# A change to a kernel

A Trainium2 kernel in Tile. Each change is traced through the code before it is run; then its result is given, and at the end why.

## The inputs

From the reference program:

~~~python
D_MODEL = 1024
BATCH = 1
SEQ = 512
DEPTH = 1
NSA_HEADS = 8
NSA_KV_GROUPS = 2
NSA_HEAD_DIM = 64
NSA_WIDTH = NSA_HEADS * NSA_HEAD_DIM
NSA_KV_WIDTH = NSA_KV_GROUPS * NSA_HEAD_DIM
CMP_LEN = 32
CMP_STRIDE = 16
CMP_HIDDEN = 256
SEL_BLOCK = 64
SEL_TOPN = 16
WINDOW = 512
Q_BLOCK = 128
ROPE_THETA = 500000.0
ROPE_DIM = NSA_HEAD_DIM // 4
RET_HEADS = 4
RET_QK_DIM = 128
RET_V_DIM = 256
RET_QK_WIDTH = RET_HEADS * RET_QK_DIM
RET_V_WIDTH = RET_HEADS * RET_V_DIM
RET_CHUNK = 128
RET_ROPE_BASE = 10000.0
RMS_EPS = 1e-6
GN_EPS = 1e-6
PROJ_SIZES = (
    NSA_WIDTH,
    NSA_KV_WIDTH,
    NSA_KV_WIDTH,
    NSA_KV_WIDTH,
    NSA_KV_WIDTH,
    NSA_KV_WIDTH,
    NSA_KV_WIDTH,
    NSA_HEADS * 3,
    NSA_WIDTH,
    RET_QK_WIDTH,
    RET_QK_WIDTH,
    RET_V_WIDTH,
    RET_V_WIDTH,
    D_MODEL,
    D_MODEL,
)
PROJ_TOTAL = sum(PROJ_SIZES)
kernel_name = "hybrid_nsa_retention_gated_block"
_drawn_inputs = setup_inputs
def setup_inputs(seed: int = 0) -> dict:
    key = jax.random.key(seed)
    ks = jax.random.split(key, 16)
    f32 = jnp.float32
    nrm = lambda k, shape, fan_in: jax.random.normal(k, shape, f32) * (fan_in ** -0.5)
    cmp_in = CMP_LEN * NSA_HEAD_DIM
    return {
        "x": jax.random.normal(ks[0], (BATCH, SEQ, D_MODEL), f32),
        "norm_pre": 1.0 + 0.05 * jax.random.normal(ks[1], (D_MODEL,), f32),
        "w_in": nrm(ks[2], (D_MODEL, PROJ_TOTAL), D_MODEL),
        "b_nsa_gate": 0.1 * jax.random.normal(ks[3], (NSA_HEADS * 3,), f32),
        "cmp_pe_k": 0.02 * jax.random.normal(ks[4], (CMP_LEN, NSA_HEAD_DIM), f32),
        "cmp_w1_k": nrm(ks[5], (cmp_in, CMP_HIDDEN), cmp_in),
        "cmp_w2_k": nrm(ks[6], (CMP_HIDDEN, NSA_HEAD_DIM), CMP_HIDDEN),
        "cmp_pe_v": 0.02 * jax.random.normal(ks[7], (CMP_LEN, NSA_HEAD_DIM), f32),
        "cmp_w1_v": nrm(ks[8], (cmp_in, CMP_HIDDEN), cmp_in),
        "cmp_w2_v": nrm(ks[9], (CMP_HIDDEN, NSA_HEAD_DIM), CMP_HIDDEN),
        "w_nsa_o": nrm(ks[10], (NSA_WIDTH, D_MODEL), NSA_WIDTH),
        "w_ret_o": nrm(ks[11], (RET_V_WIDTH, D_MODEL), RET_V_WIDTH),
        "w_out": nrm(ks[12], (D_MODEL, D_MODEL), D_MODEL),
        "norm_post": 1.0 + 0.05 * jax.random.normal(ks[13], (D_MODEL,), f32),
    }
def setup_inputs(seed=0):
    import zlib
    import numpy as np
    out = dict(_drawn_inputs(seed))
    spreads = {}
    factors = {'b_nsa_gate': 8.0, 'cmp_pe_k': 64.0, 'cmp_pe_v': 8.0}
    for name, (base, spread) in spreads.items():
        noise = np.random.default_rng([zlib.crc32(name.encode()), seed]).standard_normal(out[name].shape)
        drawn = base * np.exp(spread * noise) if base else spread * noise
        out[name] = __import__('jax').numpy.asarray(drawn.astype(out[name].dtype))
    for name, factor in factors.items():
        out[name] = (out[name] * factor).astype(out[name].dtype)
    return out
~~~

## The kernel

This version passes the check below. Parts that the changes do not touch are left out, as marked.

~~~python
from contextlib import ExitStack
import numpy as np
import concourse.bass as bass
import concourse.tile as tile
from concourse import mybir
from concourse._compat import with_exitstack
from concourse.masks import make_identity
FT = mybir.dt.float32
FR = mybir.dt.float32r
BF = mybir.dt.bfloat16
AF = mybir.ActivationFunctionType
OP = mybir.AluOpType
AX = mybir.AxisListType
PSUM = bass.MemoryType.PSUM
P = 128
SEQ, D = 512, 1024
NT = SEQ // P
KD = D // P
NEG = -3.0e38
GH = [1.0 - 2.0 ** (-5.0 - h) for h in range(4)]
C_Q, C_A, C_C, C_Z = 0, 512, 1024, 1304
C_QR, C_KR, C_VR, C_ZR, C_MA, C_MB = 1816, 2328, 2840, 3864, 4888, 5912
NR, NW = 4, 9
PLAN = (("Z", 0), ("MA", 0), ("ZR", 0), ("QK", 0), ("VR", 0), ("PAIR", 1), ("VR", 1),
        ("MB", 0), ("NO", 0), ("RO", 0), ("MA", 1), ("NO", 1), ("MB", 1), ("RO", 1))
SEVEN = (("MA", 1), ("MB", 1))
MAIN = 9
LAG, PE_LAG = 55.0, 60.0
TAIL = {"act": 110.0, "dve": 82.0, "pool": 45.0}
MARGIN = 50.0
MARGINS = {"tail_m": 250.0, "tail_qk": 250.0, "att_cmp": 0.0, "att_head": 100.0, "tail_q": 0.0, "tail_zr": 0.0, "split_lo": 100.0, "zr_end": 150.0, "tail_z": 400.0, "splitter": 250.0, "qk_end": 250.0, "ret": 20.0, "x_split": 400.0}
SOON = 2
PSOON = 3
ISSUE = 8.0
SLACK = 700.0
WAKE = 7
SIGN, SIGN_LAG = 4, 22000.0
HOLD_C = 1200.0
EARLY = 1300.0
HOLD = 800.0
OSUMS = (1, 0, 0, 0, 1, 0, 0, 0)
FIRST, NEXT, BESIDE = 6, 19, 4000.0
DVE_BIAS = 500
class Order:
    def __init__(self):
        self.now = 0.0
        self.eng = {"act": 0.0, "dve": 0.0, "pool": 0.0, "dma": 0.0}
        self.ring = 500.0
        self.flying = [0.0] * 8
        self.moving = 0.0
        self.port = 0.0
        self.after = 0.0
        self.cos, self.n = [], 0
        self.flags = set()
    def spawn(self, gen, prio):
        self.cos.append([prio, self.n, 0.0, gen])
        self.n += 1
    def need(self, *names):
        return lambda: all(n in self.flags for n in names)
    def pe(self, cost, r=0.0, after=0.0):
        cost += 0.0 if after else self.after
        self.after = after
        self.now = max(self.now, r + LAG) + cost
        return self.now + 170.0
    def begin(self, e, r=0.0, port=False):
        return max(self.eng[e], r + LAG, self.port if port else 0.0)
    def op(self, e, cost, r=0.0, port=False):
        self.eng[e] = self.begin(e, r, port) + cost + ISSUE
        if port:
            self.port = self.eng[e]
        return self.eng[e] + TAIL[e]
    def dma(self, nbytes, r=0.0, n=1):
        for _ in range(n):
            self.ring = max(self.ring, r + LAG, self.flying.pop(0) + LAG) + 475
            self.beside = self.ring < self.moving
            self.eng["dma"] = max(self.eng["dma"], self.ring + 625) + nbytes / n / (190.0 if self.beside else 380.0)
            self.flying.append(self.eng["dma"] + 910 + BESIDE * self.beside)
        return self.flying[-1]
    def sums(self, e, ns):
        self.moving = max(self.moving, e) + ns
    def run(self):
        while self.cos:
            best = None
            for c in sorted(self.cos, key=lambda c: (c[0]() if callable(c[0]) else c[0], c[1])):
                w, e = c[2] if isinstance(c[2], tuple) else (c[2], None)
                if callable(w):
                    if not w():
                        continue
                    w = 0.0
# ... lines 90 to 92 left out
                if w <= self.now:
                    best = c
                    break
                if best is None or w < best_w:
                    best, best_w = c, w
            assert best is not None, f"nothing can be issued {[c[3].__name__ for c in self.cos]} {sorted(self.flags)}"
            if isinstance(best[2], tuple):
                self.now = max(self.now, best[2][0] + LAG, self.eng[best[2][1]] - SLACK)
            elif not callable(best[2]):
                self.now = max(self.now, best[2] + LAG)
            try:
                best[2] = next(best[3])
                if best[2] is None:
                    best[2] = 0.0
            except StopIteration:
                self.cos.remove(best)
class Ring:
    def __init__(self, items, lag=0.0):
        self.free, self.lag = [(0.0, x) for x in items], lag
    def get(self):
        while not self.free:
            yield lambda: bool(self.free)
        r, x = self.free.pop(0)
        yield r + self.lag
        return x
    def put(self, x, r=0.0):
        self.free.append((r, x))
@with_exitstack
def block_kernel(ctx: ExitStack, tc, x, xT, x0s, ws, small, w2s, norm_post, rope_r, dmask, out):
    nc = tc.nc
    V, S, G, T, DMA = nc.vector, nc.scalar, nc.gpsimd, nc.tensor, nc.sync
    sp = ctx.enter_context(tc.tile_pool(name="small", bufs=1))
    cp = ctx.enter_context(tc.tile_pool(name="const", bufs=1))
    wp = ctx.enter_context(tc.tile_pool(name="wts", bufs=1))
    hp_ = ctx.enter_context(tc.tile_pool(name="hT", bufs=1))
    bp = ctx.enter_context(tc.tile_pool(name="big", bufs=1))
    rp = ctx.enter_context(tc.tile_pool(name="raw", bufs=1))
    dp = ctx.enter_context(tc.tile_pool(name="sums", bufs=1, space=bass.MemoryType.DRAM))
    ep = ctx.enter_context(tc.tile_pool(name="end", bufs=1))
    pp = ctx.enter_context(tc.tile_pool(name="ps", bufs=1, space=PSUM))
    ctx.enter_context(tc.manual_schedule())
    arena_l = bp.tile([P, 28 * 256], FT, name="arena_l", tag="low")
    arena_f = bp.tile([P, 14 * 256], FT, name="arena_f")
    arena_r = bp.tile([P, 70 * 256], FR, name="arena_r")
    def at(kb, n, dt=FT):
        o = int(kb * 256)
        if dt == FR:
            return arena_r[:, o:o + n]
        assert o >= 28 * 256 or o + n <= 28 * 256
        return arena_f[:, o - 28 * 256:o - 28 * 256 + n] if o >= 28 * 256 else arena_l[:, o:o + n]
    def f(ap):
        return ap.bitcast(FT)
    banks = [pp.tile([P, 512], FT, name=f"bank{i}") for i in range(8)]
    ACC, PS, PT, PO = (Ring(b, PE_LAG) for b in (banks[0:2], banks[2:4], banks[4:6], banks[6:8]))
    od = Order()
    def size(a):
        n = 1
        for k in a.shape[1:]:
            n *= k
        return n
    def far(a):
        return a.space == PSUM
    def near(*aps):
        return not any(far(a) for a in aps)
    def part(a, ns):
        return ns if far(a) and a.shape[0] < P else 0
    def act_ns(o, i, k=0):
        return 0.833 * size(o) + (51 + part(i, 110) if far(i) else 93) + 93 * k
    def copy_ns(o, i, k=0):
        return (1.042 if far(i) else 0.521) * size(o) + 69 + 61 * k + part(i, 93)
    def lazy(*vals):
        return sum(v is not None and not isinstance(v, (int, float)) for v in vals)
    def act(o, i, func=AF.Copy, r=0.0, **kw):
        S.activation(o, i, func, **kw)
        return od.op("act", act_ns(o, i, lazy(kw.get("bias"), kw.get("scale"))) + (95 if "accum_out" in kw else 0), r)
    def cp_any(o, i, r=0.0):
        cd = copy_ns(o, i)
        if od.begin("act", r) + act_ns(o, i) <= od.begin("dve", r, near(i)) + cd + DVE_BIAS:
            return act(o, i, r=r)
        V.tensor_copy(o, i)
        return od.op("dve", cd, r, near(i))
    def tt(o, a, b, op, r=0.0, e="dve"):
        (V if e == "dve" else G).tensor_tensor(o, a, b, op=op)
        if op == OP.pow:
            return od.op(e, 300 + 164 * size(o), r, True)
        return od.op(e, (1.042 * size(o) + 69 + max(part(a, 93), part(b, 93))) if e == "dve" else (2.36 * size(o) + 77), r, e == "pool" or near(o, a, b))
    def ts(o, a, s1, s2, op0, op1=None, r=0.0):
        if op1 is None:
            V.tensor_scalar(o, a, s1, None, op0=op0)
        else:
            V.tensor_scalar(o, a, s1, s2, op0=op0, op1=op1)
        return od.op("dve", copy_ns(o, a, lazy(s1, s2)), r, near(o, a))
    def stt(o, a, s, b, op0, op1, r=0.0):
        V.scalar_tensor_tensor(o, a, s, b, op0=op0, op1=op1)
        return od.op("dve", 1.042 * size(o) + 69 + 61 * lazy(s) + max(part(a, 93), part(b, 93)), r, near(o, a, b))
    def recip(o, a, r=0.0):
        V.reciprocal(o, a)
        return od.op("dve", 8.3 * size(o) + 66, r)
    def mm(ps, a, b, start, stop, r=0.0, cost=None):
        T.matmul(ps, a, b, start=start, stop=stop)
        return od.pe(cost or (0.4418 * size(b) + 2 if size(b) > 64 else 112 if a.shape[-1] > 64 else 54), r)
    def tr(ps, a, idn, r=0.0):
        T.transpose(ps, a, idn)
        return od.pe(86 if a.dtype == FR else 108, r, 45.0 if a.dtype == FR else 31.0)
    def mm3(ps, ah, al, bh, bl, first, last, r=0.0):
        mm(ps, ah, bh, first, False, r)
        mm(ps, ah, bl, False, False)
        return mm(ps, al, bh, False, last)
    def sub_split(lo, src, hi, r, e="dve"):
        return tt(lo, src, f(hi), OP.subtract, r, e)
    rsrow = bp.tile([P, SEQ], FT, name="rsrow")
    V.memset(rsrow[:, 0:P], 0.0)
    ident = cp.tile([P, P], FT, name="ident")
    make_identity(nc, ident)
    identr = cp.tile([P, P], FR, name="identr")
    V.tensor_copy(identr, ident)
    sg0 = bp.tile([P, 2048], FT, name="sg")
    identp = sg0[:, 512:640]
    V.tensor_copy(identp.rearrange("p (l c) -> p l c", l=16), ident.rearrange("p (c l) -> p l c", l=16))
    nhalf = cp.tile([P, 4], FT, name="nhalf")
    G.memset(nhalf, -0.5)
    hTh = hp_.tile([P, KD, SEQ], FR, name="hTh")
    hTl = hp_.tile([P, KD, SEQ], FR, name="hTl")
    qT = [at(4 * t, 1024, FR).rearrange("p (h c) -> p h c", h=8) for t in range(NT)]
    kA = at(16, 2048, FR).rearrange("p (b g c) -> p b g c", b=2, g=2)
    kB = at(24, 2048, FR).rearrange("p (b g c) -> p b g c", b=2, g=2)
    VS = at(32, 2048, FR).rearrange("p (t b g s c) -> p t b g s c", t=NT, b=2, g=2, s=2)
    Xs = [at(44 + 8 * i, 2048, FR).rearrange("p (l s c) -> p l s c", l=16, s=2) for i in range(2)]
    PHL = Ring([at(o, 1024, FR) for o in (60, 64, 40)])
    pcz = at(68, 512, FR)
    PC = Ring([pcz[0:96]])
# ... lines 224 to 228 left out
    VR = [Ring([(at(o, 512, FR), at(o + 2, 512, FR)) for o in os]) for os in ((12, 8), ())]
    Rh, Rl = at(40, 512, FR), at(42, 512, FR)
    AHL = Ring([(at(60 + 2 * i, 256, FR), at(61 + 2 * i, 256, FR)) for i in range(2)])
    KNHL = Ring([(at(64 + 2 * i, 256, FR), at(65 + 2 * i, 256, FR)) for i in range(2)])
    gah = at(44, 2048, FR).rearrange("p (j c) -> p j c", j=4)
    gal = at(52, 2048, FR).rearrange("p (j c) -> p j c", j=4)
    MO_H = [at((32 if i < 4 else 36) + 2 * i, 512, FR) for i in range(8)]
    MO_L = [at((60 if i < 4 else 44) + 2 * i, 512, FR) for i in range(8)]
    xTf = [at(2 * k, SEQ) for k in range(KD)]
    xt = [at(o, D) for o in (16, 20, 32, 24)]
    szn = at(0, 2048).rearrange("p (j c) -> p j c", j=4)
    Xk = at(24, 1024).rearrange("p (l g c) -> p l g c", l=16, g=2)
    Xv = at(28, 1024).rearrange("p (l g c) -> p l g c", l=16, g=2)
    KD6 = Ring([at(32 + 3 * i, 768) for i in range(2)])
    KD2 = Ring([at(16 + i, 256) for i in range(2)])
    NAT = Ring([bp.tile([P, 512], FT, name=f"nat{i}") for i in range(4)])
    PR = Ring([at(8 + 2 * i, 512) for i in range(8)])
    SMC = Ring([(at(27, 256).rearrange("p (h c) -> p h c", h=8), at(24, 256).rearrange("p (h c) -> p h c", h=8))])
    rtab = at(28, 512)
    zt = [[at((8 if hp else 30) + 2 * t, 512) for t in range(NT)] for hp in range(2)]
    kf = [at(38 + t, 256) for t in range(NT)]
    GB = Ring([at(16 + 2 * i, 512) for i in range(2)])
    AM = Ring([at(24 + i, 256) for i in range(2)])
    Rf = at(26, 512)
    sgw = [sg0, at(30, 2048)]
    sgs = [sgw[i // 4][:, i % 4 * 512:(i % 4 + 1) * 512] for i in range(8)]
    G1 = []
    SH, low = [], [arena_l]
    def sum_tiles():
        low[0] = t = bp.tile([P, 28 * 256], FR, name="sums", tag="low")
        v = [t[:, i * 1024:(i + 1) * 1024] for i in range(7)] + [at(40, 1024, FR)]
        v = [a.rearrange("p (k c) -> p k c", k=4) for a in v]
        SH.extend(zip(v[0::2], v[1::2]))
    XR, OT = [], []
    loads, off = [], 0
    osums, psums, issued = [], [], [0]
    s02, s1, s3, s21 = (dp.tile([P, n + 16], FT, name=f"s{i}")[:, 0:n] for i, n in enumerate((2048, 1024, 1024, 1024)))
    stab = [s02[:, 0:1024], s1, s02[:, 1024:2048], s3]
    two = lambda a: a.rearrange("p (j n) -> p j n", j=2)
    hsums = [(two(s02), s21.unsqueeze(1).broadcast_to([P, 2, 1024])), (s1, stab[0]), (s3, s1)]
    sload, svoff = {}, []
    tsv = [dp.tile([P, 2064], FT, name=f"t{i}")[:, 0:2048] for i in range(4)]
    mark = sp.tile([P, 1], FT, name="mark")
    for pieces in stream_shape():
        if pieces == "seven":
            b11, b12, b21, b22 = (ws[off + i * P * 1024:off + (i + 1) * P * 1024].rearrange("(p n) -> p n", p=P)
                                  for i in range(4))
            t1, t2, t3, t4 = (t[:, len(svoff) * 1024:(len(svoff) + 1) * 1024] for t in tsv)
            if not svoff:
                for w in (11, 12, 10, 13):
                    sload[len(loads)] = w
                    loads.append((stab[w - 10], [1024]))
            svoff.append(off)
            loads.extend((a, [1024]) for a in (b11, b21, t2, t3, t1, t4, b22))
            off += 4 * P * 1024
            continue
        if pieces in ("pair", "out"):
            b11, b12, b21, b22 = (ws[off + 2 * q * P * 1024:off + (2 * q + 2) * P * 1024]
                                  .rearrange("(j p n) -> p j n", j=2, p=P) for q in range(4))
            t1, t2, t3, t4 = (two(dp.tile([P, 2064], FT, name=f"{pieces}{i}")[:, 0:2048]) for i in range(4))
            (osums if pieces == "out" else psums).extend(
                ((t1, b11), (t3, b12), (t2, b11), (t4, b21), (t1, b12), (t3, b22), (t2, t3), (t4, t2)))
            for n, q in enumerate((b11, t3, t2, t4, t1, b21, b22)):
                if pieces == "pair" and n in (1, 2, 4, 6):
                    sload[len(loads)] = w = {1: 2, 2: 1, 4: 0, 6: 3}[n]
                    loads.append((stab[w], [1024]))
                loads.extend((q[:, j, :], [1024]) for j in range(2))
            off += 8 * P * 1024
            continue
# ... lines 298 to 302 left out
    t1, t2, t3, t4 = map(two, tsv)
    sums = ((t1, b11), (t3, b12), (t2, b11), (t4, b21), (t1, b12), (t3, b22), (t2, t3), (t4, t2))
    seq = [(o, a, i >= 4) for s in (psums, sums, osums) for i, (o, a) in enumerate(s)]
    for i, h in zip((4, 7, 9), hsums):
        seq[i:i] = [(*h, True)]
    def add_sums(n):
        for _ in range(n):
            o, a, add = seq[issued[0]]
            if add:
                G.dma_start(o, a, accum_op=OP.add)
            else:
                G.dma_start(o, a)
            od.sums(od.op("pool", 1000.0), 6000.0 if add else 3500.0)
            issued[0] += 1
    def weight_sums():
        yield od.need("hq")
        G.tensor_copy(mark, last[0])
        od.op("pool", 70.0, last[1])
        add_sums(FIRST)
        yield od.need("hq", "Z0")
        G.tensor_copy(mark, szn[:, 0, 0:1])
        od.op("pool", 70.0, zready[0])
        add_sums(NEXT)
    raws, parts, done = [], [], []
    WC = [tuple(at(44, 4480, FR)[:, (2 * p + i) * 280:(2 * p + i + 1) * 280] for i in range(2)) for p in range(KD)]
    def in_ring(p):
        return min(p, KD) + max(p - 2 * KD, 0) - sum(min(max(p - 2 * i, 0), 2) for i in sload)
    hook = {}
    def load_next():
        i = len(raws)
        if i < len(loads):
            raw = rp.tile([P, 1024], FT, name="raw", tag="raw", bufs=NR)
# ... lines 335 to 348 left out
    SB = {w: (at(o, 1024, FR), at(o + 4, 1024, FR)) for w, o in ((2, 24), (1, 8), (0, 24), (3, 8))}
    sfree = {}
    def used_up(r):
        done.append(r)
    nxt = [0]
    def splitter():
        for i, (_, pieces) in enumerate(loads):
            n = sum(pieces)
            for k in range(2):
# ... lines 358 to 379 left out
                else:
                    hi = wp.tile([P, 512], FR, name="whi", tag="whi", bufs=NW)
                    lo = wp.tile([P, 512], FR, name="wlo", tag="wlo", bufs=NW)
# ... lines 383 to 393 left out
    def split_lo(p, hi, lo, src, vh, vl, r):
        yield lambda: rank(p)() == 0 or od.eng["dve"] <= od.now + SLACK
        yield r
        if sload.get(p // 2, 0) % 10 == 1:
            r = stt(vl, src, -1.0, f(vh), OP.mult, OP.subtract, r)
        else:
            r = sub_split(vl, src, vh, r)
        yield lambda: len(parts) == p
        parts.append((hi, lo, r))
        if p % 2 and len(raws) <= p // 2 + NR:
            load_next()
    used, wanted = [0], [0]
    def rank(p):
        return lambda: 0 if p <= wanted[0] + (PSOON if p in pairp else SOON) else 4
    pairp = range(2 * min(sload) - 4, 2 * sorted(sload)[3] + 6)
    class Block:
        def __init__(self, nk, n):
            self.base, self.nk, self.n = used[0], nk, n
            used[0] += nk
        def views(self, kt):
            hi, lo, r = parts[self.base + kt]
            return hi[:, :self.n], lo[:, :self.n], r
        def ready(self, kt):
            i = self.base + kt
            wanted[0] = max(wanted[0], i)
            return parts[i][2] + PE_LAG if i < len(parts) else (lambda: i < len(parts))
    def nat(blk, t, n, last, lh=None, ll=None, c0=0, wait=None):
        ps = yield from ACC.get()
        lh = lh or (lambda kt: hTh[:, kt, t * P:(t + 1) * P])
        ll = ll or (lambda kt: hTl[:, kt, t * P:(t + 1) * P])
        for kt in range(blk.nk):
            if wait:
# ... lines 426 to 434 left out
    def tra(blk, j, last, mh, ml):
        ps = yield from ACC.get()
        for kt in range(blk.nk):
            yield blk.ready(kt)
            wh, wl, r = blk.views(kt)
            c = slice(j * P, (j + 1) * P)
            mm(ps, wh[:, c], mh(kt), kt == 0, False, r)
            mm(ps, wh[:, c], ml(kt), False, False)
            e = mm(ps, wl[:, c], mh(kt), False, kt == blk.nk - 1)
            if last:
                used_up(e)
        return ps, e
    hT_of = (lambda kt: hTh[:, kt, :]), (lambda kt: hTl[:, kt, :])
    x0 = sg0[:, 0:KD + 256]
    gpk = cp.tile([P, KD], FT, name="gpk")
    gp = x0[:, 0:KD]
    cst = cp.tile([P, NT * 32 + 24 + 32], FT, name="cst")
    ss = cp.tile([P, NT], FT, name="ss")
    rs3 = cp.tile([P, 3, NT], FT, name="rs3")
    xTr, hready = [0.0] * KD, [0.0] * KD
    xr_, rsr, rwr = {}, [0.0], [0.0]
    def load_xT(k):
        c0 = 0 if k else 256
        DMA.dma_start(xTf[k][:, c0:], xT[k * P:(k + 1) * P, c0:])
        xTr[k] = od.dma(P * (SEQ - c0) * 4)
    def load_x(t):
        DMA.dma_start(xt[t], x[t * P:(t + 1) * P, :])
        xr_[t] = od.dma(P * D * 4)
    def h_split():
        for k in range(KD):
            yield lambda: xTr[k] > 0
            for c, v in h_parts(k):
                yield xTr[k], "act"
                e = act(hTh[:, k, c], v, r=xTr[k], scale=gp[:, k:k + 1])
            od.spawn(h_low(k, e), 0)
    def h_parts(k):
        return ((slice(0, 256), x0[:, KD:KD + 256]), (slice(256, 512), xTf[0][:, 256:512])) if k == 0 else ((slice(0, 512), xTf[k]),)
    def h_low(k, e):
        for c, v in h_parts(k):
            yield e, "dve"
            hready[k] = stt(hTl[:, k, c], v, gp[:, k:k + 1], f(hTh[:, k, c]), OP.mult, OP.subtract, e)
        od.flags.add(f"h{k}")
        od.spawn(signed(k, hready[k]), SIGN)
    def signed(k, e):
        if k == 0:
            ts(ngp, gp, -1.0, None, OP.mult)
        yield e + SIGN_LAG, "act"
        v = [x0[:, KD:KD + 256] if k == 0 else xTf[k][:, 0:256], xTf[k][:, 256:512]]
        o = [xTf[k][:, i * 256:(i + 1) * 256] for i in range(2)]
        for i in range(2):
# ... lines 485 to 487 left out
        for t, i in ((stab[2], 1), (stab[1], 1), (s21, 0)) if k < 4 else ((stab[0], 0), (stab[3], 1)):
            DMA.dma_start(t[:, c], o[i])
            od.dma(P * 1024, e)
        signs[0] += 1
        if signs[0] == KD:
            last.extend((o[1][:, 0:1], e))
            od.flags.add("hq")
    ngp = cp.tile([P, KD], FT, name="ngp")
    signs, last = [0], []
    def norms():
# ... lines 498 to 509 left out
        ps = yield from PT.get()
        for t in range(NT):
            e = tr(ps[:, t * P:(t + 1) * P], rs3[:, 0, t:t + 1].broadcast_to([P, P]), ident, rsr[0])
        yield e, "act"
        rwr[0] = act(rsrow, ps, r=e)
        PT.put(ps, rwr[0])
        od.flags.add("rsrow")
    def rs(t, i=0):
        return rs3[:, i, t:t + 1]
    maskp = cp.tile([P, 512], FT, name="maskp")
    cmask = cp.tile([P, NT, 32], FT, name="cmask")
    ropen = cst[:, 0:NT * 32].rearrange("p (t c) -> p t c", t=NT)
    bg = cst[:, NT * 32:NT * 32 + 24]
    gate = cp.tile([P, NT, 24], FT, name="gate")
    kc = cp.tile([P, 2, 2, 32], FR, name="kc")
    vcs = cp.tile([96, 2, 2, 64], FR, name="vcs")
    pes = [cst[:, NT * 32 + 24 + 16 * i:NT * 32 + 40 + 16 * i] for i in range(2)]
    w2 = [at(38 + i, 256).rearrange("p (k r c) -> p k r c", k=2, r=2) for i in range(2)]
    dm = at(20, 512).rearrange("p (h c) -> p h c", h=4)
    def dup(a, n=2):
        return a.unsqueeze(1).broadcast_to([P, n, a.shape[-1]])
    def rope16(v, t, shape, r, e="dve"):
        n = int(np.prod(shape))
        pat = {1: "p (a c) -> p a c", 2: "p (a b c) -> p a b c"}[len(shape)]
        kw = dict(zip("ab", shape))
        t1, t2 = (at(41 + 0.5 * i, n * 16).rearrange(pat, **kw) for i in range(2))
        def bc(a):
            c = a.shape[-1]
            for _ in shape:
                a = a.unsqueeze(1)
            return a.broadcast_to([P, *shape, c])
# ... lines 541 to 546 left out
    def doubled(kn, a, b, kd, r):
        n = (b - a) // 64
        V.tensor_copy(kd.rearrange("p (a r c) -> p a r c", a=n, r=2),
                      kn[:, a:b].rearrange("p (a c) -> p a c", c=64).unsqueeze(2).broadcast_to([P, n, 2, 64]))
        return od.op("dve", 0.53 * n * P + 70, r, True)
    def keysT(kd, off, br, t, r):
        ps = yield from PT.get()
        yield r + PE_LAG
        for g in range(2):
            e = tr(ps[:, g * P:(g + 1) * P], kd[:, off + g * P:off + (g + 1) * P], ident, r)
        yield e, "act"
        v = ps[:, 0:256].rearrange("p (g c) -> p g c", g=2)
# ... lines 559 to 564 left out
    def vals(src, br, t, r):
        for g in range(2):
            sv = src[:, g * 64:(g + 1) * 64]
            e = act(VS[:, t, br, g, g, :], sv, r=r)
            e = sub_split(VS[:, t, br, g, 1 - g, :], sv, VS[:, t, br, g, g, :], e)
        return e
    def tail_a(t, ps, e, ring):
        yield od.need("const", "rs")
        kn = yield from NAT.get()
        yield max(e, constr["rope"], rsr[0]), "act"
        e = act(kn, ps, r=e, scale=rs(t))
# ... lines 576 to 581 left out
        ev = vals(kn[:, 384:512], 0, t, 0.0)
        NAT.put(kn, ev)
        yield e + HOLD
        yield from keysT(kd, 512, 0, t, e)
# ... lines 586 to 632 left out
    def gates():
        yield od.need("C0", "C1", "C2", "C3")
        e = act(gate, gate, AF.Tanh, scale=0.5)
        yield e, "dve"
        ts(gate, gate, 0.25, 0.25, OP.mult, OP.add, e)
        od.flags.add("gate")
    def x_split(i):
        X, xs = (Xk, Xv)[i], Xs[i]
        yield od.need("A0", "A1", "A2", "A3", "edges")
        v = X.rearrange("p l g c -> p l (g c)")
        e = act(xs[:, :, 0, :], v)
        yield e, "dve"
        xr[i] = sub_split(xs[:, :, 1, :], v, xs[:, :, 0, :], e)
        od.flags.add(f"xs{i}")
        if "xs0" in od.flags and "xs1" in od.flags:
            load_rtab(0, max(xr))
# ... lines 649 to 746 left out
    def av(t, g, st, mv, r):
        a = avs[t, g]
        e = mm(a["po"], st, mv, a["n"] == 0, a["n"] == a["total"] - 1, r)
        a["n"] += 1
        a["e"] = e
        return e
    def att_cmp(t):
# ... lines 754 to 765 left out
        mx = sp.tile([P, 8], FT, name="mx", tag="mx", bufs=2)
# ... lines 767 to 773 left out
        zc = sp.tile([P, 8], FT, name="zc", tag="zc", bufs=2)
# ... lines 775 to 845 left out
    def attention():
        for t in reversed(range(NT)):
# ... lines 848 to 854 left out
            for g in range(2):
                for brs in ([(0, 1)] if t <= 1 else [(0,), (1,)]):
                    slots = []
                    stat = sp.tile([P, 3, 4 * len(brs)], FT, name=f"stat{len(brs)}", tag=f"stat{len(brs)}", bufs=3)
# ... lines 859 to 885 left out
    def att_out():
        for t, g in ((t, g) for t in reversed(range(NT)) for g in range(2)):
            yield lambda: (t, g) in avs
            a = avs[t, g]
            po = yield from PO.get()
            a["po"] = po
            od.spawn(att_sum(t, g, po), 1)
# ... lines 893 to 897 left out
        low = yield from NAT.get()
# ... lines 899 to 916 left out
    ATT = tuple(f"att{t}{g}" for t in range(NT) for g in range(2))
# ... lines 918 to 922 left out
        sg = yield from NAT.get()
# ... lines 924 to 933 left out
    def load_rtab(i, r):
        rtr[0] = od.dma(P * 2048, r)
        DMA.dma_start(rtab, rope_r[i // 4, i % 4 * P:(i % 4 + 1) * P, :])
    def tail_qk(hp, t, ps, e, ring=ACC):
# ... lines 938 to 975 left out
    def pair():
        blk = Block(36, 512)
        X, Q = [(yield from ACC.get())], []
        U, Z = (maskp, at(22, 512)), zt[1]
        p1, p7, u1, fr, n_at = [], [], [], {}, (0, 6, 12, 16, 22, 26, 32)
        def quarter(i, j):
            def of(s, m):
                c = slice((1 - i) * 256 + m * P, (1 - i) * 256 + (m + 1) * P)
                return hTh[:, 4 * j + s, c], hTl[:, 4 * j + s, c]
            return of
        def summed(w):
            def of(s, m):
                c = slice(s * 256 + m * P, s * 256 + (m + 1) * P)
                return SB[w][0][:, c], SB[w][1][:, c]
            return of
        def kept(ps, dst, lst, e):
            yield od.need(*ATT)
            yield e, "act"
            lst.append(act(dst, ps, r=e))
        def joined(ps, src, lst, m, e, key, dst):
            yield lambda: len(lst) == 2
            yield max(e, lst[m]), "dve"
            fr[key, m] = e = tt(dst, ps, src, OP.add, max(e, lst[m]))
            return e
        def qk_end(t, ps, src, lst, m, e, key):
            if key == 5:
                yield od.need(f"qkv1{m}")
                e = max(e, qkv[m])
            e = yield from joined(ps, src, lst, m, e, key, U[m])
            if key == 5:
                PS.put(ps, e)
            od.spawn(tail_qk(1, t, U[m], e, None), 1)
# ... lines 1008 to 1029 left out
        for n, (ps, of, so) in enumerate(plan):
# ... lines 1031 to 1083 left out
    def ret(hp, t, ps, e):
# ... lines 1085 to 1165 left out
        mv = sp.tile([P, 2, 2], FT, name="mv", tag="mv", bufs=2)
        rv = sp.tile([P, 2], FT, name="rv", tag="rv", bufs=2)
        for a in range(2):
            st = sp.tile([P, 6], FT, name="st", tag="st", bufs=4)
# ... lines 1170 to 1188 left out
        for a in range(4):
            e = tr(pt[:, a * P:(a + 1) * P], gb[:, a * P:(a + 1) * P], ident)
        GB.put(gb, e)
        yield e, "act"
# ... lines 1193 to 1215 left out
    RETA = tuple(f"ret{hp}{t}" for hp in range(2) for t in range(NT))
    def tail_m(half, i, ps, e):
        if half == 0 and i >= 4:
            yield od.need(f"ret0{i - 4}")
        if half == 1:
            yield od.need(*[f"mg{k}" for k in range(4)])
        yield e, "dve"
        e = tt(sgs[i], ps, rsrow, OP.mult, e)
        ACC.put(ps, e)
        yield e, "act"
        e = act(sgs[i], sgs[i], AF.Tanh, r=e, scale=0.5)
        sgr[i] = e
        od.flags.add(f"sg{half}{i}")
    sgr = [0.0] * 8
    def end_loads():
        t = bp.tile([P, 28 * 256], FT, name="ends", tag="low")
        v = [t[:, o * 256:o * 256 + D] for o in range(0, 28, 4)]
        OT.extend(v[0:4])
        XR.extend([at(30, D), at(34, D), *v[4:7]])
        DMA.dma_start(XR[4], norm_post.rearrange("(o n) -> o n", o=1).broadcast_to([P, D]))
        for t in range(2, 4):
            DMA.dma_start(XR[t], x[t * P:(t + 1) * P, :])
            od.dma(P * 4096)
    def h_sums():
        yield od.need("ga", *RETA)
        sum_tiles()
        for w, i in ((11, 0), (12, 1), (10, 2), (13, 3)):
            SB[w] = tuple(a.rearrange("p k c -> p (k c)") for a in SH[i])
            sfree[w] = max(gar[0], gbr[0])
        od.flags.add("sums")
    sblk = []
    def product(blk, n, mh, ml, wait):
        ps = yield from ACC.get()
# ... lines 1249 to 1264 left out
    def seven(name, half):
        if not sblk:
            sblk.append(Block(8, 512))
            for _ in range(8):
# ... lines 1269 to 1275 left out
        for n, (m, summed) in enumerate(ops):
            mh, ml = SH[m] if summed else m
            ps, e = yield from product(blk, n, mh, ml, summed)
            od.spawn(seven_end(st, n, ps, e), 1)
    def seven_end(st, n, ps, e):
        yield lambda: st.get("done", 0) == n
        v = ps.rearrange("p (m c) -> p m c", m=2)
        if n == 0:
            st["u"] = yield from NAT.get()
            yield e, "act"
            st["ur"] = act(st["u"], ps, r=e)
# ... lines 1287 to 1290 left out
        if n == 3:
            st["w"] = yield from NAT.get()
        yield max(e, st["ur"], st.get("wr", 0.0)), "dve"
        u, w = st["u"], st.get("w")
        uv = u.rearrange("p (m c) -> p m c", m=2)
        r = max(e, st["ur"])
        def gate_of(i, j, b, r):
            c = slice((1 - i) * 256, (2 - i) * 256)
            bv = b.rearrange("p (m c) -> p m c", m=2)
            if st["off"]:
                sg = [(sgw[1].rearrange("p (f c) -> p f c", f=4)[:, 2 * j:2 * j + 2, c], v, bv)]
            elif j:
                sg = [(at(38, 1024).rearrange("p (f c) -> p f c", f=2)[:, :, c], v, bv)]
            else:
                sg = [(G1[m][:, c].unsqueeze(1), v[:, m:m + 1, :], bv[:, m:m + 1, :]) for m in range(2)]
            for g, a, b in sg:
                r = tt(g, a, b, OP.add, r)
            return [g for g, _, _ in sg], r
        sg = None
# ... lines 1310 to 1350 left out
    def ga_split():
        es = []
        for j in range(4):
            yield od.need(f"qkend{j // 2}", *ATT)
            yield qend[j // 2], "act"
            es.append(act(gah[:, j, :], szn[:, j, :], r=qend[j // 2]))
        for j in range(4):
            yield od.need(f"qkend{2 + j // 2}")
            yield max(es[j], qend[2 + j // 2]), "dve"
            gar[0] = sub_split(gal[:, j, :], szn[:, j, :], gah[:, j, :], max(es[j], qend[2 + j // 2]))
        od.flags.add("ga")
    gar = [0.0]
    def tail_ya(half, ft, ps, e):
        yield od.need(f"sg{half}{ft}")
        yield max(e, sgr[ft]), "dve"
        a = (sgs, G1)[half][ft]
        e = stt(a, a, 1.0, ps, OP.add, OP.mult, e)
        ACC.put(ps, e)
        od.flags.add(f"ya{half}{ft}")
    def tail_yb(half, ft, ps, e):
        yield od.need(f"ya{half}{ft}", f"sg{half}{4 + ft}")
        yield max(e, sgr[4 + ft]), "dve"
        e = stt(sgs[4 + ft], sgs[4 + ft], 1.0, ps, OP.add, OP.mult, e)
        ACC.put(ps, e)
        a = (sgs, G1)[half][ft]
        e = tt(a, a, sgs[4 + ft], OP.add, e)
        if half:
# ... lines 1378 to 1382 left out
    RS = Ring([rsrow[:, 0:256], rsrow[:, 256:512]])
    sor = [[0.0] * 4 for _ in range(2)]
    def mo_split(k, a, n, r):
        e = act(MO_H[k][:, 0:n], a[:, 0:n], r=r)
        yield e, "dve"
        e = sub_split(MO_L[k][:, 0:n], a[:, 0:n], MO_H[k][:, 0:n], e)
        od.flags.add(f"mg{k}")
        return e
    def s_split(i, c, a, r):
        e = act(hTh[:, i, c], a, r=r)
        yield e, "dve"
        return sub_split(hTl[:, i, c], a, hTh[:, i, c], e)
    def s_early(s):
        yield od.need("end00", "end01", "end10", "end11")
        t = yield from RS.get()
        yield 0.0, "dve"
        e = tt(t, sgs[s][:, 0:256], sgs[s][:, 256:512], OP.subtract)
        yield e, "act"
        sor[0][s] = yield from s_split(2 * s + 1, slice(0, 256), t, e)
        RS.put(t, sor[0][s])
        od.flags.add(f"se{s}")
    def s_late(s, r):
        yield r, "dve"
        m0, m1, t = sgs[s], G1[s], sgs[4 + s]
        e = tt(t[:, 0:256], m1[:, 256:512], m0[:, 256:512], OP.subtract, r)
        e = stt(t[:, 256:512], t[:, 0:256], -1.0, m0[:, 0:256], OP.mult, OP.subtract, e)
# ... lines 1409 to 1417 left out
        yield e, "act"
        s4r[s] = e = yield from s_split(2 * s + 1, slice(256, 512), m0[:, 256:512], e)
        od.flags.add(f"s4{s}")
        if all(f"s4{i}" in od.flags for i in range(4)):
            for t in range(2):
                DMA.dma_start(at(30 + 4 * t, D), x[t * P:(t + 1) * P, :])
                od.dma(P * 4096, max(s4r))
    s4r = [0.0] * 4
    mor = [0.0] * 8
    G1.extend([maskp, at(28, 512), at(38, 512), at(40, 512)])
    ss2 = cp.tile([P, NT, 2], FT, name="ss2")
    p1, p7 = [], []
    def keep(ps, lst, e, dst=None):
        if dst is None:
            dst = yield from NAT.get()
        else:
            yield od.need("s42", "s43")
        yield e, "act"
        e = act(dst, ps, r=e)
        lst.append((dst, e))
    def tail_o(t, i, ps, e, plus=None):
# ... lines 1439 to 1452 left out
        if i:
            e = ts(ss2[:, t, 1:2], ss2[:, t, 1:2], ss2[:, t, 0:1], 4e-6, OP.add, OP.add, ea)
            r2 = sp.tile([P, 1], FT, name="rr", tag="rr", bufs=4)
            er = tt(r2, ss2[:, t, 1:2], nhalf[:, 0:1], OP.pow, e, "pool")
            od.flags.add(f"pow{t}")
        tt(o, src, XR[4][:, hc], OP.mult, ea)
        if not i:
            return
        yield er, "dve"
# ... lines 1462 to 1465 left out
        for a, b in ((0, 512), (512, D)) if t != 1 else ((0, 384), (384, 768), (768, D)):
            e = stt(OT[t][:, a:b], OT[t][:, a:b], r2, XR[t][:, a:b], OP.mult, OP.add, er)
            DMA.dma_start(out[t * P:(t + 1) * P, a:b], OT[t][:, a:b])
    free = {}
    def out_seven():
        blk = Block(28, 512)
        X = [(yield from PS.get()), (yield from PS.get())]
        Q = [(yield from PS.get()), (yield from PS.get())]
        Y, u1 = [], []
        def quarter(i, j):
            def of(s, m):
                c = slice(i * 256 + m * P, i * 256 + (m + 1) * P)
                return MO_H[4 * j + s][:, c], MO_L[4 * j + s][:, c]
            return of, lambda s: (f"mg{4 * j + s}", mor, 4 * j + s)
        def summed(w):
            def of(s, m):
                c = slice(w % 2 * 256 + m * P, w % 2 * 256 + (m + 1) * P)
                return hTh[:, 2 * s + w // 2, c], hTl[:, 2 * s + w // 2, c]
            return of, lambda s: (f"sl{s}", sor[1], s) if w < 2 else (f"se{s}", sor[0], s) if w == 2 else (f"s4{s}", s4r, s)
# ... lines 1485 to 1487 left out
        for n, (ps, (of, src)) in enumerate(plan):
# ... lines 1489 to 1518 left out
            for m in range(2):
# ... lines 1520 to 1525 left out
                elif n == 2:
                    od.spawn(keep(ps[m], u1, e, G1[2 + m]), 1)
                elif n == 3:
                    od.spawn(tail_o(2 + m, 0, ps[m], e, (u1, m)), 1)
# ... lines 1530 to 1533 left out
    def flip():
        yield 0.0, "act"
        act(XR[4][:, 512:D], XR[4][:, 512:D], scale=-1.0)
    def masks():
        G.memset(maskp, 0.0)
        G.affine_select(out=maskp[:, 384:512], in_=maskp[:, 384:512], compare_op=OP.is_ge, fill=-NEG, base=0,
                        pattern=[[-1, P]], channel_multiplier=1)
        G.memset(cmask, 0.0)
        G.affine_select(out=cmask, in_=cmask, compare_op=OP.is_ge, fill=NEG, base=-31,
                        pattern=[[P, NT], [-16, 32]], channel_multiplier=1)
        for g in range(2):
            G.tensor_copy(vcs[:, g, 1 - g, :], maskp[0:96, 0:64])
            G.tensor_copy(vcs[64:96, g, g, :], maskp[64:96, 0:64])
            G.tensor_copy(pcz[64:96, g * 256:(g + 1) * 256], maskp[64:96, 0:256])
    def edges():
        yield od.need("rs")
        yield rsr[0] + 200.0
        for X in (Xk, Xv):
            G.memset(X[64:128, :, :, 31:32], 0.0)
            od.op("pool", 65)
        G.tensor_copy(gpk, gp)
        od.op("pool", 80)
        od.flags.add("edges")
    def const_loads():
        DMA.dma_start(cst, small)
        constr["rope"] = od.dma(P * 736)
        DMA.dma_start(at(38, 512), w2s)
        od.dma(P * 2048)
        od.flags.add("const")
    constr = {}
    def main():
        blk = Block(8, 512)
        acc = []
        for ring in (PS, PS, PO, PO):
            acc.append((ring, (yield from ring.get())))
        for k in range(KD):
            yield lambda: xTr[k] > 0
            yield xTr[k] + 1000.0
# ... lines 1572 to 1574 left out
            for i, (lh, w) in enumerate(((hTh, wh), (hTl, wh), (hTh, wl))):
                for t in range(NT):
                    if i == 1 and t == 0:
                        yield od.need(f"h{k}")
                        yield hready[k] + PE_LAG
                    e = mm(acc[t][1], lh[:, k, t * P:(t + 1) * P], w, k + i == 0, k + i == KD + 1, r)
                    if k == KD - 1 and i == 2:
                        od.spawn(tail_a(t, acc[t][1], e, acc[t][0]), 1)
                yield
            used_up(e)
        blk = Block(8, 280)
        for t in range(NT):
            ps, e = yield from nat(blk, t, 280, t == NT - 1)
            od.spawn(tail_c(t, ps, e), 1)
        for i in range(2):
# ... lines 1590 to 1593 left out
        for t in reversed(range(NT)):
            ps, e = yield from nat(blk, t, 512, t == 0)
            od.spawn(tail_q(t, ps, e), 1)
        for i in range(2):
# ... lines 1598 to 1638 left out
    for _ in range(WAKE):
# ... lines 1640 to 1674 left out
def stream_shape():
    yield [512, 512]
    yield from [[1024]] * 3
    yield from [[560]] * 4
    yield from [[1024]] * (4 + 8)
    for b in PLAN:
        yield from ["seven"] if b in SEVEN else ["pair"] if b[0] == "PAIR" else [[1024]] * (2 if b[0] == "NO" else 4)
    yield "out"
# ... lines 1683 to 1686 left out
    def quarters(w):
        return [a for r in range(2) for c in range(2) for a in pair(w[r * 512:(r + 1) * 512, c * 512:(c + 1) * 512])]
# ... lines 1689 to 1715 left out
def kernel(**inputs):
# ... lines 1717 to 1720 left out
    def add(name, a):
        a = np.ascontiguousarray(a)
        arrays[f"in_{name}_dram"] = a
        args.append(nc.dram_tensor(f"in_{name}_dram", a.shape, mybir.dt.from_np(a.dtype), kind="ExternalInput").ap())
# ... lines 1725 to 1731 left out
    add("small", np.concatenate([rope_n.reshape(NT, P, 32).transpose(1, 0, 2).reshape(P, NT * 32),
                                 np.tile(np.asarray(inputs["b_nsa_gate"]).reshape(1, 24), (P, 1)), *pes], axis=1))
    w2 = [np.asarray(inputs[f"cmp_w2_{n}"]).reshape(2, P, 64).transpose(1, 0, 2) for n in "kv"]
# ... lines 1735 to 1738 left out
    args.append(nc.dram_tensor("out_0_dram", (SEQ, D), FT, kind="ExternalOutput").ap())
# ... lines 1740 to 1744 left out
~~~

## The check

Each version is built for the chip and then run in the instruction-level simulator with its race detector on. The run must end, and the outputs must be finite and agree with the reference within bounds. A version can fail by a data race, a semaphore race, a deadlock, NaN or inf, wrong values, a read of memory that it has not written, or a refusal by the build. The simulator fills memory that was never written with NaN and refuses most reads of bytes that still belong to an earlier tile. Tile gives a tile its slot at its first write; tiles of one tag take their slots in the order in which the code first writes them, while other ready work may be reordered; a deadlock over slots is found when the kernel is built. The race detector takes semaphore waits and drains, with what follows from them, as order. Queue order serves between TensorE's matmuls and transposes, except in the row-tile case below; on another engine it does not order a compute instruction's write after an earlier compute instruction's read, whatever the distance. It also counts as data races, when nothing orders them, two engines on one PSUM bank and 32-partition quadrant, reads included; two matmuls from different row tiles of one tiling mode into one bank and quadrant; and two Pool instructions in which different Q7 cores both read or both write the same 16 partitions, the cores being counted from each operand's start partition. A wait on an engine's compute instruction covers its earlier compute instructions. Most reads of SBUF or PSUM bytes last written under another tensor's name are refused, padding included.

## Change 1, to the kernel above

~~~diff
--- before.py
+++ after.py
@@ -121,6 +121,17 @@
 def block_kernel(ctx: ExitStack, tc, x, xT, x0s, ws, small, w2s, norm_post, rope_r, dmask, out):
     nc = tc.nc
     V, S, G, T, DMA = nc.vector, nc.scalar, nc.gpsimd, nc.tensor, nc.sync
+    nc.alloc_sbuf_tensor("room", [P, 58 * 256], FT)
+    low, made = nc.sbuf_base - 58 * 1024, {}
+    def words(kb, n, dt=FT):
+        key = int(kb * 1024), n, dt
+        if key not in made:
+            made[key] = nc.alloc_sbuf_tensor_at(f"{'words' if dt == FT else 'shorts'}{key[0]}_{n}", [P, n], dt,
+                                                offset=low + key[0])
+        return made[key].ap()
+    def short(a):
+        kb, n = next(k[:2] for k, t in made.items() if t.name == a.tensor.name)
+        return bass.AP(tensor=words(kb / 1024, n, FR).tensor, offset=a.offset, ap=a.ap)
     sp = ctx.enter_context(tc.tile_pool(name="small", bufs=1))
     cp = ctx.enter_context(tc.tile_pool(name="const", bufs=1))
     wp = ctx.enter_context(tc.tile_pool(name="wts", bufs=1))
@@ -131,15 +142,13 @@
     ep = ctx.enter_context(tc.tile_pool(name="end", bufs=1))
     pp = ctx.enter_context(tc.tile_pool(name="ps", bufs=1, space=PSUM))
     ctx.enter_context(tc.manual_schedule())
-    arena_l = bp.tile([P, 28 * 256], FT, name="arena_l", tag="low")
-    arena_f = bp.tile([P, 14 * 256], FT, name="arena_f")
     arena_r = bp.tile([P, 70 * 256], FR, name="arena_r")
     def at(kb, n, dt=FT):
         o = int(kb * 256)
         if dt == FR:
             return arena_r[:, o:o + n]
-        assert o >= 28 * 256 or o + n <= 28 * 256
-        return arena_f[:, o - 28 * 256:o - 28 * 256 + n] if o >= 28 * 256 else arena_l[:, o:o + n]
+        assert o + n <= 42 * 256
+        return words(kb, n)
     def f(ap):
         return ap.bitcast(FT)
     banks = [pp.tile([P, 512], FT, name=f"bank{i}") for i in range(8)]
@@ -192,6 +201,8 @@
         T.matmul(ps, a, b, start=start, stop=stop)
         return od.pe(cost or (0.4418 * size(b) + 2 if size(b) > 64 else 112 if a.shape[-1] > 64 else 54), r)
     def tr(ps, a, idn, r=0.0):
+        if a.tensor.name.startswith("words"):
+            ps, a, idn = ps.bitcast(FR), short(a), identr if idn is ident else identp
         T.transpose(ps, a, idn)
         return od.pe(86 if a.dtype == FR else 108, r, 45.0 if a.dtype == FR else 31.0)
     def mm3(ps, ah, al, bh, bl, first, last, r=0.0):
@@ -206,8 +217,8 @@
     make_identity(nc, ident)
     identr = cp.tile([P, P], FR, name="identr")
     V.tensor_copy(identr, ident)
-    sg0 = bp.tile([P, 2048], FT, name="sg")
-    identp = sg0[:, 512:640]
+    sg0 = words(50, 2048)
+    identp = words(52, 128, FR)
     V.tensor_copy(identp.rearrange("p (l c) -> p l c", l=16), ident.rearrange("p (c l) -> p l c", l=16))
     nhalf = cp.tile([P, 4], FT, name="nhalf")
     G.memset(nhalf, -0.5)
@@ -241,7 +252,7 @@
     Xv = at(28, 1024).rearrange("p (l g c) -> p l g c", l=16, g=2)
     KD6 = Ring([at(32 + 3 * i, 768) for i in range(2)])
     KD2 = Ring([at(16 + i, 256) for i in range(2)])
-    NAT = Ring([bp.tile([P, 512], FT, name=f"nat{i}") for i in range(4)])
+    NAT = Ring([words(42 + 2 * i, 512) for i in range(4)])
     PR = Ring([at(8 + 2 * i, 512) for i in range(8)])
     SMC = Ring([(at(27, 256).rearrange("p (h c) -> p h c", h=8), at(24, 256).rearrange("p (h c) -> p h c", h=8))])
     rtab = at(28, 512)
@@ -253,10 +264,9 @@
     sgw = [sg0, at(30, 2048)]
     sgs = [sgw[i // 4][:, i % 4 * 512:(i % 4 + 1) * 512] for i in range(8)]
     G1 = []
-    SH, low = [], [arena_l]
+    SH = []
     def sum_tiles():
-        low[0] = t = bp.tile([P, 28 * 256], FR, name="sums", tag="low")
-        v = [t[:, i * 1024:(i + 1) * 1024] for i in range(7)] + [at(40, 1024, FR)]
+        v = [words(4 * i, 1024, FR) for i in range(7)] + [at(40, 1024, FR)]
         v = [a.rearrange("p (k c) -> p k c", k=4) for a in v]
         SH.extend(zip(v[0::2], v[1::2]))
     XR, OT = [], []
@@ -445,7 +455,7 @@
                 used_up(e)
         return ps, e
     hT_of = (lambda kt: hTh[:, kt, :]), (lambda kt: hTl[:, kt, :])
-    x0 = sg0[:, 0:KD + 256]
+    x0 = words(50, KD + 256)
     gpk = cp.tile([P, KD], FT, name="gpk")
     gp = x0[:, 0:KD]
     cst = cp.tile([P, NT * 32 + 24 + 32], FT, name="cst")
@@ -1228,8 +1238,7 @@
         od.flags.add(f"sg{half}{i}")
     sgr = [0.0] * 8
     def end_loads():
-        t = bp.tile([P, 28 * 256], FT, name="ends", tag="low")
-        v = [t[:, o * 256:o * 256 + D] for o in range(0, 28, 4)]
+        v = [at(o, D) for o in range(0, 28, 4)]
         OT.extend(v[0:4])
         XR.extend([at(30, D), at(34, D), *v[4:7]])
         DMA.dma_start(XR[4], norm_post.rearrange("(o n) -> o n", o=1).broadcast_to([P, D]))
~~~

### Trace

1. The hunks, in order.
- Hunk 1: reserves raw SBUF `room`, 58 KiB per partition. `words(kb, n, dt)` makes one named tensor per (offset, n, dtype) inside it. `short(a)` builds a float32r tensor over the bytes of a `words` tensor.
- Hunk 2: drops pool tiles `arena_l` (28 KiB, tag `low`) and `arena_f` (14 KiB). `at(kb, n)` in FT now returns `words(kb, n)`.
- Hunk 3: `tr` on a `words…` source switches to `short(a)`, an FR view of `ps`, and `identr` or `identp`.
- Hunk 4: `sg0` becomes `words12800…`-style tensor at KiB 50, 2048 elements; `identp` becomes an FR tensor at KiB 52, 128 elements.
- Hunk 5: the four `NAT` tiles become `words` at KiB 42, 44, 46, 48.
- Hunk 6: `sum_tiles` uses FR `words(4*i, 1024)`, i = 0..6, in place of tile `sums`.
- Hunk 7: `x0` becomes its own tensor at KiB 50, 264 elements.
- Hunk 8: `end_loads` uses `at(o, D)`, o = 0..24, in place of tile `ends`.

2. Names. `key[0] = int(kb*1024)` is in bytes, so the name in step 1 for `sg0` is corrected: it is `words51200_2048`. `x0` is `words51200_264`, `identp` is `shorts53248_128`, and the `NAT` tensors are `words43008_512`, `words45056_512`, `words47104_512`, `words49152_512`.

3. Space. Removed from pool `big`: tag `low` 28 KiB, `arena_f` 14 KiB, `sg` 2048×4 = 8192 bytes, four `nat` of 2048 bytes each. The sum is 28+14+8+8 = 58 KiB. Added: `room` 58×256×4 = 59392 bytes = 58 KiB. The total is unchanged.

4. Layout inside `room`. `at` asserts `o + n <= 42*256`; the largest printed uses, among them `at(38, 1024)`, `at(40, 512)` and `at(41.5, 128)`, end at KiB 42. `NAT` covers 42 to 50. `sg0` covers 50 to 58, ending at byte 59392, the edge of `room`. `identp` at KiB 52 is element 512 of `sg0`, the old `sg0[:, 512:640]`. `x0` spans 1056 bytes from KiB 50 and stops short of 52. All offsets are multiples of 512 bytes, so 4-byte alignment holds. The diff's `low = nc.sbuf_base - 58*1024` takes the base to have advanced past `room`; the definition of `sbuf_base` is not printed.

5. Shadowing of `low`. `words` closes over the `low` of `block_kernel`. The old `SH, low = [], [arena_l]` is removed in hunk 6. `low = yield from NAT.get()` sits inside a nested generator and binds a local there. The offset stays an integer.

6. The lookup in `short`. `kb, n = k[:2]` gives bytes; `words(kb/1024, n, FR)` recomputes `int(kb/1024*1024)`, exact because 1024 is a power of two. `next(...)` has returned before `made` grows, so the dictionary is not changed during iteration. Both dtypes are 4 bytes and the shape is equal, so `a.offset` and `a.ap` address the same bytes. Addressing is right; the name differs: `shorts…` against `words…`.

7. Operands of the new transpose. Data FR, identity FR, output `ps.bitcast(FR)`. The Trainium skill (PSUM — Partial Sum Buffer) states that a transpose writes its input dtype uncast to PSUM, so an FR output view matches an FR input, and it is 4 bytes wide. `identr` is an FR tile written by `V.tensor_copy(identr, ident)`. `identp` is written by VectorE under `shorts53248_128` and read under that same name. The `tr` in `norms` reads `rs3`, a pool tile, and keeps the FT path. The old code already had an FR cost branch in `tr`. Whether the builder checks that an FR operand was produced as FR, the Trainium skill does not say; no printed line refuses it.

8. Who writes the bytes that `short(a)` reads, under that name? Follow `keysT(kd, 512, 0, t, e)` from `tail_a`. `kd` is sliced at `off + g*P` with off = 512, up to column 768, so it is a `KD6` item: `at(32, 768)` = `words32768_768` or `at(35, 768)` = `words35840_768`. `doubled` writes it with `V.tensor_copy(kd.rearrange(...), ...)` under the `words` name.
- First trip, g = 0: source `kd[:, 512:640]`, name starts with `words`, so the PE reads `shorts32768_768` elements 512 to 640.
- g = 1: elements 640 to 768 of the same tensor.
- Second ring slot: `shorts35840_768`, same columns.
The tensor `shorts32768_768` is created inside `short` and only passed as the transpose's source. No printed instruction has it as an output. The bytes were last written under a `words` name. The check refuses a read of bytes last written under another tensor's name, so this read is refused on every schedule.

9. The same shape recurs in `ret`: `tr(pt[...], gb[:, a*P:(a+1)*P], ident)` with `gb` from `GB`, `words16384_512` and `words18432_512`; a = 0..3 reads `shorts16384_512`, never written under that name. It comes later than step 8.

10. Ordering of those reads. Before the change `kd` was a slice of a pool tile, and the transpose waited on the copy through the tile's access history. Now writer and reader are different raw tensors outside any pool. `yield r + PE_LAG` and `od.pe` only steer the order of issue in Python; they emit no semaphore. If dependencies follow tensor names, the VectorE write of `kd` and the TensorE read have no wait between them, which is a race on the same instruction as step 8. Whether dependencies on `alloc_sbuf_tensor_at` tensors go by address is not printed.

11. Earlier reads. `x0` is loaded in lines left out and read as `gp = x0[:, 0:KD]` and `x0[:, KD:KD+256]`, all under `words51200_264` if the load targets `x0`. `xTf[k]` is `words{2048k}_512`, written by `load_xT` and read by `h_split` under one name; for k = 0 columns 256:512 are loaded and read. `xt[2]` is `words32768_1024` and overlaps both `KD6` slots (KiB 32 to 36): the write to `kd` must follow the reads in `norms`; `tail_a` waits on flag `rs`, a Python flag, and the chain through `rs(t)` in `act(kn, ps, scale=rs(t))` then `doubled` gives a true data order. That reuse is closed up to the transpose.

12. Removed waits. Tag `low` with one buffer ordered `arena_l`, `sums`, `ends` through slot release. Those waits are gone; `shorts0_1024` and `words0_1024` now overlay `szn` (`words0_2048`) without them. Each is written before it is read under its own name as far as printed. `XR[0] = at(30, D)` and `at(30 + 4*t, D)` in `s_late` share a key and agree. `w2s` is loaded under `words38912_512` and read as `w2` under `words38912_256` and `words39936_256`: a second name mismatch, met at the compression stage, whose reading lines are left out.

13. Weighing. Space and operand legality show no printed refusal. The name mismatch of step 8 is certain on every schedule once the run reaches `keysT`, and steps 9 and 12 back it up. A race from lost dependencies (steps 10, 12) is possible, rests on unprinted tracking, and might strike earlier, for instance between a load into `xTf` and its read. A build refusal over FR operands is a lesser possibility. The forecast is a refused read of bytes held under another tensor's name.

Verdict before the run: it reads memory that it has not written, or goes out of bounds (chance of passing: 10 in 100).

### Result

The version read memory that it had not written, or went out of bounds.

~~~text
RuntimeError: Attempt to read data for sbuf tensor words38912_256_141 (id: 49) accessed memory that's potentially conflicting with
  - words38912_512_176 (line 129, id: 68)
~~~

## Why change 1 failed

Another version passed the same check. Against the failing version:

~~~diff
--- before.py
+++ after.py
@@ -534,7 +534,8 @@
     kc = cp.tile([P, 2, 2, 32], FR, name="kc")
     vcs = cp.tile([96, 2, 2, 64], FR, name="vcs")
     pes = [cst[:, NT * 32 + 24 + 16 * i:NT * 32 + 40 + 16 * i] for i in range(2)]
-    w2 = [at(38 + i, 256).rearrange("p (k r c) -> p k r c", k=2, r=2) for i in range(2)]
+    w2s_ = at(38, 512)
+    w2 = [w2s_[:, i * 256:(i + 1) * 256].rearrange("p (k r c) -> p k r c", k=2, r=2) for i in range(2)]
     dm = at(20, 512).rearrange("p (h c) -> p h c", h=4)
     def dup(a, n=2):
         return a.unsqueeze(1).broadcast_to([P, n, a.shape[-1]])
@@ -1433,7 +1434,7 @@
                 od.dma(P * 4096, max(s4r))
     s4r = [0.0] * 4
     mor = [0.0] * 8
-    G1.extend([maskp, at(28, 512), at(38, 512), at(40, 512)])
+    G1.extend([maskp, at(28, 512), *(at(38, 1024)[:, i * 512:(i + 1) * 512] for i in range(2))])
     ss2 = cp.tile([P, NT, 2], FT, name="ss2")
     p1, p7 = [], []
     def keep(ps, lst, e, dst=None):
@@ -1566,7 +1567,7 @@
     def const_loads():
         DMA.dma_start(cst, small)
         constr["rope"] = od.dma(P * 736)
-        DMA.dma_start(at(38, 512), w2s)
+        DMA.dma_start(w2s_, w2s)
         od.dma(P * 2048)
         od.flags.add("const")
     constr = {}
~~~

Hunk 2 of the change makes `at` return `words(kb, n)`, one tensor per offset, length and dtype. `const_loads` writes `DMA.dma_start(at(38, 512), w2s)`: 38×1024 = 38912, so `words38912_512`, 2048 bytes. `w2` is built from `at(38 + i, 256)`: `words38912_256` and `words39936_256`, 1024 bytes each. The first read of `words38912_256` finds bytes last written under `words38912_512`, the pair in the message. The reading line is left out; the reader is likely `w2[0]`, since `kf[0]` shares the tensor but serves the later retention stage.

The rule is the check's own: most reads of bytes last written under another tensor's name are refused. In the original kernel the same lines were safe because both `at` calls were slices of one tile, `arena_f`, from element 2560.

The repair binds `w2s_ = at(38, 512)`, slices `w2` from it and loads into it. Writer and reader share a tensor again, which cures the mismatch. The other hunk does the same for `G1[2]` and `G1[3]`, which `G1.extend` made from `at(38, 512)` and `at(40, 512)` while `gate_of` takes the same bytes as `at(38, 1024)`; the failing run stopped at the `w2` pair.

By the code, the addresses and data are unchanged, so likely only the checker objects; whether the read waits on the DMA across two names is not printed, and nothing was run on a chip.

The trace in hindsight. The outcome was reached by a wrong main cause. Step 12 names the real pair, `words38912_512` against `words38912_256`, but ranks it second.

Step 8, "this read is refused on every schedule", and step 13, "certain on every schedule", are false: the passing version keeps `short(a)` in `tr`, and no such read is refused, step 9's included. Why they are accepted, the message does not say.

The trace also missed a third pair of names in printed lines: `gate_of` writes views of `at(38, 1024)`, `words38912_1024`, and `tail_ya` reads `G1[ft]`, `words38912_512` and `words40960_512` for ft = 2 and 3. Step 4 lists `at(38, 1024)` and `at(40, 512)` only for their ends.

The pass also settles, for the build and the simulator only, the race doubt of step 10, the lost `low` waits of step 12 and the float32r refusal of step 7. Names, offsets and the 58 KiB sum recount correctly. Steps 11 and 12 rested on left-out load and read lines.

To carry over. When slices of one arena tile become separately named tensors keyed by offset and length, list every buffer's writer and reader keys and look first for a region written at one length and read at another, as `at(38, 512)` against `at(38, 256)`.
